# A change to a kernel

A Trainium2 kernel in Tile. Each change is traced through the code before it is run; then its result is given, and at the end why.

## The inputs

From the reference program:

~~~python
D_MODEL = 1024
BATCH = 1
SEQ = 512
DEPTH = 2
EPS = 1e-6
SSD_HEAD_DIM = 64
SSD_INNER = D_MODEL
SSD_HEADS = SSD_INNER // SSD_HEAD_DIM
SSD_GROUPS = 2
SSD_STATE = 128
SSD_CONV = 4
SSD_CHUNK = 128
SSD_XBC = SSD_INNER + 2 * SSD_GROUPS * SSD_STATE
MLA_HEADS = D_MODEL // 128
MLA_NOPE = 128
MLA_ROPE = 64
MLA_V = 128
MLA_Q_LORA = D_MODEL // 2
MLA_KV_LORA = D_MODEL // 4
MLA_QBLOCK = 128
ROPE_THETA = 10000.0
GDN_HEAD_K = 128
GDN_HEAD_V = 128
GDN_V_HEADS = D_MODEL // GDN_HEAD_V
GDN_QK_HEADS = GDN_V_HEADS // 2
GDN_CONV = 4
GDN_CHUNK = 64
GDN_QK = GDN_QK_HEADS * GDN_HEAD_K
GDN_VW = GDN_V_HEADS * GDN_HEAD_V
GDN_QKV = 2 * GDN_QK + GDN_VW
N_BRANCH = 3
D_FF = 4 * D_MODEL
IN_SIZES = (SSD_INNER, SSD_XBC, SSD_HEADS, MLA_Q_LORA, MLA_KV_LORA, MLA_ROPE,
            GDN_QKV, GDN_VW, GDN_V_HEADS, GDN_V_HEADS, N_BRANCH * D_MODEL)
kernel_name = 'hybrid_ssd_mla_gdn_parallel_block'
~~~

The reference program's inputs, by name, type and shape:

~~~text
x: float32 [1, 512, 1024]
positions: int32 [1, 512]
norm1_g: float32 [2, 1024]
w_in: float32 [2, 1024, 9568]
ssd_conv_w: float32 [2, 4, 1536]
ssd_conv_b: float32 [2, 1536]
ssd_dt_bias: float32 [2, 16]
ssd_a_log: float32 [2, 16]
ssd_d: float32 [2, 16]
ssd_norm_g: float32 [2, 1024]
mla_q_norm_g: float32 [2, 512]
mla_w_uq: float32 [2, 512, 1536]
mla_kv_norm_g: float32 [2, 256]
mla_w_ukv: float32 [2, 256, 2048]
gdn_conv_w: float32 [2, 4, 2048]
gdn_dt_bias: float32 [2, 8]
gdn_a_log: float32 [2, 8]
gdn_norm_g: float32 [2, 128]
w_ssd_out: float32 [2, 1024, 1024]
w_mla_out: float32 [2, 1024, 1024]
w_gdn_out: float32 [2, 1024, 1024]
w_out: float32 [2, 1024, 1024]
norm2_g: float32 [2, 1024]
w_up: float32 [2, 1024, 4096]
w_down: float32 [2, 4096, 1024]
final_norm_g: float32 [1024]
~~~

## The kernel

This version passes the check below. Parts that the changes do not touch are left out, as marked.

~~~python
import itertools
from contextlib import ExitStack, nullcontext
import numpy as np
import concourse.bass as bass
import concourse.tile as tile
from concourse import mybir
from concourse._compat import with_exitstack
F32 = mybir.dt.float32
F32R = mybir.dt.float32r
BF16 = mybir.dt.bfloat16
I32 = mybir.dt.int32
AF = mybir.ActivationFunctionType
ALU = mybir.AluOpType
AX = mybir.AxisListType
PSUM = bass.MemoryType.PSUM
DRAM = bass.MemoryType.DRAM
P = 128
S = 512
T = S // P
D = 1024
KD = D // P
EPS = 1e-6
O_SZ, O_XBC, O_DT, O_CQ, O_CKV, O_KR = 0, 1024, 2560, 2576, 3088, 3344
O_GQ, O_GK, O_GV, O_GZ, O_GB, O_GA, O_GATE = 3408, 3920, 4432, 5456, 6480, 6488, 6496
NF = 352
NBLK = 5
HALVES = (slice(0, S // 2), slice(S // 2, S))
PARAMS = ('gdn_conv_w', 'ssd_conv_w', 'ssd_conv_b', 'norm1_g', 'ssd_norm_g', 'mla_q_norm_g', 'mla_kv_norm_g',
          'gdn_norm_g', 'norm2_g')
ROWS = ('ssd_dt_bias', 'gdn_dt_bias', 'ssd_a_log', 'gdn_a_log')
# ... lines 31 to 46 left out
def hybrid_kernel(ctx, tc, a, out, depth=2, taps=None):
# ... lines 48 to 50 left out
    def mk(pl, shape, dt, tag, bufs=None):
        return pl.tile(shape, dt, tag=tag, name=f"{tag}_{next(uid)}", bufs=bufs)
    def tap(name, ap):
        if taps and name in taps:
            sync.dma_start(taps[name], ap)
    def f32(ap):
        return ap.bitcast(F32)
    def bc_mid(ap, n):
        sh = list(ap.shape)
        return ap.unsqueeze(1).to_broadcast([sh[0], n] + sh[1:])
    def bc_last(ap, n):
        sh = list(ap.shape)
        return ap.unsqueeze(len(sh)).to_broadcast(sh + [n])
    cst = ctx.enter_context(tc.tile_pool(name="cst", bufs=1))
    sp = ctx.enter_context(tc.tile_pool(name="sp", bufs=1))
    wp = ctx.enter_context(tc.tile_pool(name="wp", bufs=4))
    lp = ctx.enter_context(tc.tile_pool(name="lp", bufs=1))
    ps_acc = ctx.enter_context(tc.tile_pool(name="ps_acc", bufs=4, space=PSUM))
    ps_sm = ctx.enter_context(tc.tile_pool(name="ps_sm", bufs=3, space=PSUM))
    dr = ctx.enter_context(tc.tile_pool(name="dr", bufs=1, space=DRAM))
    def acc_bank():
        return mk(ps_acc, [P, 512], F32, "acc")
    def y_bank():
        return mk(ps_sm, [P, 512], F32, "yt", 1)
    def sm_bank():
        return mk(ps_sm, [P, 512], F32, "sm")
# ... lines 77 to 79 left out
    def blk(i):
        return ct[:, i * P : (i + 1) * P]
# ... lines 82 to 91 left out
    def load_constants():
        sync.dma_start(ct[:, P : NBLK * P], cm[:, P : NBLK * P])
        sync.dma_start(inv_c, cm[:, (NBLK + 2) * P : (NBLK + 2) * P + 2])
        dve.tensor_copy(id_b, ident)
# ... lines 96 to 121 left out
    def split_half(raw, hold=None, first=True):
        n = raw.shape[1]
        hi, lo = hold or (mk(wp, [P, n], F32R, "whi"), mk(wp, [P, n], F32R, "wlo"))
        with tc.high_priority() if first else nullcontext():
            act.copy(hi, raw)
            dve.tensor_tensor(lo, raw, f32(hi), ALU.subtract)
        return hi, lo
    def weights_raw(w2d, c0, n, k0, kt):
        raw = mk(wp, [P, kt * n], F32, "wraw", 2)
        sync.dma_start(raw.rearrange("p (k n) -> p k n", n=n),
                       w2d[k0 * P : (k0 + kt) * P, c0 : c0 + n].rearrange("(k p) n -> p k n", p=P))
        return raw
    def weights(w2d, c0, n, K, hold=None, raw0=None):
        kt = min(1024 // n, K // P)
        step = 512 // n
        for k0 in range(0, K // P, kt):
            given = raw0 is not None and k0 == 0
            raw = raw0 if given else weights_raw(w2d, c0, n, k0, kt)
            for q in range(0, kt, step):
                hi, lo = split_half(raw[:, q * n : (q + step) * n], hold and hold[k0 + q], not given)
                v = lambda x: x.rearrange("p (k n) -> p k n", n=n)
                yield k0 + q, v(hi), v(lo)
    def mm3(o, ah, al, bh, bl, start, stop, more=False):
        pe.matmul(o, ah, bh, start=start, stop=False, skip_group_check=more)
        pe.matmul(o, ah, bl, start=False, stop=False, skip_group_check=more)
        pe.matmul(o, al, bh, start=False, stop=stop, skip_group_check=more)
    def dense_F(gen, cols, K, xh, xl, mid=None, banks=None, after=None):
        pss = banks or [acc_bank() for _ in cols]
        last = K // P - 1
        if mid:
            gen = list(gen)
            for i, hf in enumerate(HALVES):
                for ps, c in zip(pss, cols):
                    for k0, wh, wl in gen:
                        for k in range(wh.shape[1]):
                            kk = k0 + k
                            mm3(ps[:, hf], wh[:, k, c], wl[:, k, c], xh[kk][:, hf], xl[kk][:, hf], kk == 0, kk == last)
                if i == 0:
                    mid()
            return pss
        for k0, wh, wl in gen:
            for ps, c in zip(pss, cols):
                for k in range(wh.shape[1]):
                    a_, b_ = wh[:, k, c], wl[:, k, c]
                    mm3(ps[: a_.shape[1], :], a_, b_, xh[k0 + k], xl[k0 + k], k0 + k == 0, k0 + k == last)
            if after:
                after()
        return pss
    def tiles(n):
        return [slice(i, i + P) for i in range(0, n, P)]
    def dense_T(gen, n, K, xh, xl, evac, cols=lambda w: w, hook=None):
        pss = [acc_bank()[:, :n] for _ in range(T)]
        last = K // P - 1
        def part(w, ts):
            k0, wh, wl = w
            for t in ts:
                tok = slice(t * P, (t + 1) * P)
                for k in range(wh.shape[1]):
                    kk = k0 + k
                    mm3(pss[t], xh[kk][:, tok], xl[kk][:, tok], cols(wh[:, k, :]), cols(wl[:, k, :]), kk == 0, kk == last)
# ... lines 182 to 193 left out
    def split_act(hi, lo, src):
        with tc.high_priority(30):
            act.copy(hi, src)
            dve.tensor_tensor(lo, src, f32(hi), ALU.subtract)
    def split_gain(hi, lo, ps, g):
        act.activation(hi, ps, AF.Copy, scale=g)
        dve.scalar_tensor_tensor(lo, ps, g, f32(hi), ALU.mult, ALU.subtract)
    def rsq(o, ss, scale, eps, exp=None):
        dve.tensor_scalar(o, ss, scale, eps, ALU.mult, ALU.add)
        pool.tensor_tensor(o, o, (exp if exp is not None else nhalf)[:, : o.shape[1]], ALU.pow)
    def silu2(o, x):
        act.activation(o, x, AF.Tanh, scale=0.5)
        dve.scalar_tensor_tensor(o, o, 1.0, x, ALU.add, ALU.mult)
    def hilo_tags(pl, base, n=KD, w=S):
        return ([mk(pl, [P, w], F32R, f"{base}h{k}") for k in range(n)],
                [mk(pl, [P, w], F32R, f"{base}l{k}") for k in range(n)])
    def square(o, x, pl, tag, bufs=2):
        jk = mk(pl, [P, 512], F32, tag, bufs)
        act.activation(jk, x, AF.Square, accum_out=o)
    def row_scale(ss):
        rs = mk(sp, [P, 1], F32, "nrs", 4)
        dve.tensor_tensor(rs, ss[:, 0:1], ss[:, 1:2], ALU.add)
        rsq(rs, rs, 1.0 / D, EPS)
        return rs
    def norm_half(i, xs, ssq, gcol, pl, hs, ls, tag="xr", bufs=4):
        xr = []
        for t in (2 * i, 2 * i + 1):
            rs = row_scale(ssq[t])
            xr.append(mk(pl, [P, D], F32, tag, bufs))
            dve.tensor_scalar(xr[-1], xs[t], rs, None, ALU.mult)
        for k in range(0, KD, 2):
            ps = sm_bank()
            for j in range(4):
                kk = k + j // 2
                pe.transpose(ps[:, j * P : (j + 1) * P], xr[j % 2][:, kk * P : (kk + 1) * P], ident)
            for j in range(2):
                split_gain(hs[k + j][:, HALVES[i]], ls[k + j][:, HALVES[i]], ps[:, j * 256 : (j + 1) * 256], gcol(k + j))
    def load_params(ly, rows=True):
        pc = mk(sp, [P, 163], F32, "pc", 2)
        sync.dma_start(pc, a["pcols"][ly])
        prow = mk(sp, [P, 48], F32, "prow", 2)
        if rows:
            load_rows(prow, ly)
        return pc, prow
    def load_rows(prow, ly):
        sync.dma_start(prow, a["prows"][ly].partition_broadcast(P))
    def front_raw(ly, q):
        raw = mk(wp, [P, 2 * NF], F32, "wraw", 2)
        sync.dma_start(raw, a["w_front"][ly, q])
        return raw
    def front_weights(ly, raws):
        res = []
        for q in range(KD // 2):
            given = q < len(raws)
            raw = raws[q] if given else front_raw(ly, q)
            for i in range(2):
                hold = [mk(lp, [P, NF], F32R, "mix", 8) for _ in range(2)] if q < 2 else None
                res.append(split_half(raw[:, i * NF : (i + 1) * NF], hold, not given))
        return res
    h_pool = ExitStack()
    hpl = h_pool.enter_context(tc.tile_pool(name="hp", bufs=1, reuse_waits="tile"))
    xpl = hpl
    xt = mk(hpl, [P, T, D], F32, "h")
    xsrc = a["x"][0]
    warm = y_bank()
    for i in range(16):
        pe.matmul(warm[:, :P], ident, ident, start=True, stop=True)
    ssq = []
    for t in range(T):
        if t == 2:
            params = load_params(0, False)
        ss = mk(sp, [P, 2], F32, "nss", 4)
        for i in range(2):
            if t == 2 and i == 1:
                raws0 = [front_raw(0, q) for q in range(2)]
            hf = slice(i * 512, (i + 1) * 512)
            sync.dma_start(xt[:, t, hf], xsrc[t * P : (t + 1) * P, hf])
            if t == i == 1:
                jk = mk(hpl, [P, 512], F32, "hj", 2)
                dve.scalar_tensor_tensor(jk, xt[:, t, hf], 1.0, xt[:, t, hf], ALU.mult, ALU.mult, accum_out=ss[:, i : i + 1])
            else:
                square(ss[:, i : i + 1], xt[:, t, hf], hpl, "hj")
        ssq.append(ss)
    xh, xl = hilo_tags(lp, "x")
    norm_half(0, [xt[:, t] for t in range(T)], ssq, lambda k: params[0][:, 124 + k : 125 + k], hpl, xh, xl)
    for ly in range(depth):
        w_in = a["w_in"][ly]
        pc, prow = params
        gconv = lambda j, c: pc[:, j * 16 + c : j * 16 + c + 1]
        sconv = lambda j, c: pc[:, 64 + j * 12 + c : 64 + j * 12 + c + 1]
        col = lambda i: pc[:, 112 + i : 113 + i]
        sconv_b, g_n1, g_ssd, g_q, g_kv, g_gdn, g_n2, c_d = 0, 12, 20, 28, 32, 34, 35, 43
        fw = front_weights(ly, [] if ly else raws0)
        ck_tok = [mk(lp, [P, 256], F32, f"yh{4 + t}") for t in range(T)]
        kr_tok = mk(lp, [P, T, P], F32, "yl4")
        sv = mk(lp, [P, T, 32], F32, "yl5")
        def front(ts):
            pss = [acc_bank()[:, :NF] for _ in ts]
            for k, (wh, wl) in enumerate(fw):
                for t, ps in zip(ts, pss):
                    tok = slice(t * P, (t + 1) * P)
                    mm3(ps, xh[k][:, tok], xl[k][:, tok], wh, wl, k == 0, k == KD - 1)
            for t, ps in zip(ts, pss):
                act.copy(ck_tok[t], ps[:, :256])
                dve.tensor_copy(kr_tok[:, t].rearrange("p (i n) -> p i n", i=2), bc_mid(ps[:, 256:320], 2))
                dve.tensor_copy(sv[:, t], ps[:, 320:])
        front((0, 1))
        norm_half(1, [xt[:, t] for t in range(T)], ssq, lambda k: col(g_n1 + k), xpl, xh, xl)
        if ly == 0:
            load_constants()
            load_rows(prow, 0)
# ... lines 305 to 307 left out
        ml = mp.enter_context(tc.tile_pool(name="ml", bufs=1, reuse_waits="tile"))
        if ly == 0:
            rope_tables(ml)
        cum = mk(sp, [P, T, 24], F32, "cum")
        d_c, d_p = (mk(dr, [T, 24 * P], F32, n, 2) for n in ("d_c", "d_p"))
        d_r = mk(dr, [2, S], F32, "d_r", 2)
        def step_sizes():
# ... lines 315 to 319 left out
            act.activation(e1, e1, AF.Exp, scale=-1.0)
            s1 = w24("sps")
            dve.tensor_scalar(s1, e1, 2.0, None, ALU.add)
            dve.reciprocal(s1, s1)
            dve.tensor_tensor(s1, s1, e1, ALU.mult)
            s2 = w24("spq")
            dve.tensor_tensor(s2, s1, s1, ALU.mult)
            dve.tensor_scalar(e1, s2, 1.0 / 15.0, None, ALU.mult)
            for n in (13, 11, 9, 7, 5, 3):
                dve.scalar_tensor_tensor(e1, e1, 1.0 / n, s2, ALU.add, ALU.mult)
            dve.scalar_tensor_tensor(e1, e1, 1.0, s1, ALU.add, ALU.mult)
            dve.tensor_scalar(v, v, 0.0, None, ALU.max)
            spl = w24("spl")
            dve.scalar_tensor_tensor(spl, e1, 2.0, v, ALU.mult, ALU.add)
            aexp = mk(sp, [P, 24], F32, "aexp")
            act.activation(aexp, prow[:, 24:48], AF.Exp)
            g24 = mk(sp, [P, T, 24], F32, "g24")
            dve.scalar_tensor_tensor(g24, spl, -1.0, bc_mid(aexp, T), ALU.mult, ALU.mult)
            ps = sm_bank()
            g24f = g24.rearrange("p t n -> p (t n)")
            for i, m in enumerate((incl, gt, ones)):
                pe.matmul(ps[:, i * 96 : (i + 1) * 96], m, g24f, start=True, stop=True)
            dve.tensor_copy(cum.rearrange("p t n -> p (t n)"), ps[:, :96])
            pc_ = sm_bank()
            pe.transpose(pc_[:96, :P], cum.rearrange("p t n -> p (t n)"), ident)
            rows = mk(ml, [96, P], F32, "crow")
            act.copy(rows, pc_[:96, :P])
            sync.dma_start(d_c.rearrange("t (n l) -> (t n) l", l=P), rows)
            prows = mk(ml, [96, P], F32, "crowe")
            act.activation(prows, pc_[:96, :P], AF.Exp)
            sync.dma_start(d_p.rearrange("t (n l) -> (t n) l", l=P), prows)
            dec = mk(sp, [P, 3, T, 24], F32, "dec")
            act.activation(dec.rearrange("p i t n -> p (i t n)"), ps[:, :288], AF.Exp)
            ndec = mk(sp, [P, T, 8], F32, "ndec")
            dve.tensor_scalar(ndec, dec[:, 0, :, 16:24], -1.0, None, ALU.mult)
            beta = mk(sp, [P, T, 8], F32, "beta")
            act.activation(beta, sv[:, :, 24:32], AF.Tanh, scale=0.5)
            dve.tensor_scalar(beta, beta, 0.5, 0.5, ALU.mult, ALU.add)
            dtq = mk(sp, [P, T, 16], F32, "dtq")
            dve.tensor_scalar(dtq, spl[:, :, 0:16], 0.25, None, ALU.mult)
            dsk = mk(sp, [P, 8], F32, "dsk")
            dve.tensor_scalar(dsk, pc[:, 112 + c_d : 120 + c_d], 0.25, None, ALU.mult)
            tap("spl", spl)
            tap("dec", dec)
            tap("beta", beta)
            return dec, ndec, beta, dtq, dsk
        def seg_exp(o, t, h0):
            of = o.rearrange("p i l -> p (i l)")
            sync.dma_start(of, d_c[t, h0 * P : (h0 + 4) * P].partition_broadcast(P))
            for i in range(4):
                act.activation(o[:, i], o[:, i], AF.Relu, scale=-1.0, bias=cum[:, t, h0 + i : h0 + i + 1])
            act.activation(of, of, AF.Exp, scale=-1.0)
        mixed = [None] * KD
        def out_proj(w2d, br, yh, yl, pl, part=range(4), after=None, make=None):
            for dp in part:
                tg = []
                for j, ps in enumerate(dense_F(weights(w_in, O_GATE + br * D + dp * 256, 256, D), tiles(256), D, xh, xl, after=after)):
                    t_ = make(dp, j) if make else mk(pl, [P, S], F32, "cva", 2)
                    act.activation(t_, ps, AF.Tanh, scale=0.5)
                    tg.append(t_)
                for j, ps in enumerate(dense_F(weights(w2d, dp * 256, 256, D), tiles(256), D, yh, yl, after=after)):
                    d = 2 * dp + j
                    if mixed[d] is None:
                        mixed[d] = mk(lp, [P, S], F32, "mix", 8)
                        dve.scalar_tensor_tensor(mixed[d], tg[j], 1.0, ps, ALU.add, ALU.mult)
                    else:
                        dve.scalar_tensor_tensor(tg[j], tg[j], 1.0, ps, ALU.add, ALU.mult)
                        dve.tensor_tensor(mixed[d], mixed[d], tg[j], ALU.add)
        def latent(pl, tok, width, gi, nm):
            nk = width // P
            ss = mk(sp, [P, T], F32, "lss")
            for t in range(T):
                jk = mk(ml, [P, width], F32, "pn3", 2)
                act.activation(jk, tok[t], AF.Square, accum_out=ss[:, t : t + 1])
            rs = mk(sp, [P, T], F32, "lrs")
            rsq(rs, ss, 1.0 / width, EPS)
            for t in range(T):
                dve.tensor_scalar(tok[t], tok[t], rs[:, t : t + 1], None, ALU.mult)
            hs, ls = hilo_tags(pl, nm, nk)
            for k in range(nk):
                ps = sm_bank()
                for t in range(T):
                    pe.transpose(ps[:, t * P : (t + 1) * P], tok[t][:, k * P : (k + 1) * P], ident)
                split_gain(hs[k], ls[k], ps, col(gi + k))
            return hs, ls
        cqh, cql = hilo_tags(ml, "cq", 4)
        cq_sq = []
        def query_latent(i):
            for j, ps in enumerate(dense_F(weights(w_in, O_CQ + 256 * i, 256, D), tiles(256), D, xh, xl)):
                k = 2 * i + j
                split_gain(cqh[k], cql[k], ps, col(g_q + k))
                cq_sq.append(mk(ml, [P, S], F32, "pn3", 2))
                act.activation(cq_sq[-1], ps, AF.Square)
                if k:
                    dve.tensor_tensor(cq_sq[0], cq_sq[0], cq_sq[k], ALU.add)
        def rope(src):
            sw_ = mk(lp, [P, S], F32, "mix", 8)
            for i in range(4):
                sync.dma_start(sw_[32 * i : 32 * i + 32], src[32 * (i ^ 1) : 32 * (i ^ 1) + 32])
            ta = mk(lp, [P, S], F32, "mix", 8)
            dve.tensor_tensor(ta, src, cosT, ALU.mult)
            dve.tensor_tensor(sw_, sw_, sinT, ALU.mult)
            dve.tensor_tensor(ta, ta, sw_, ALU.add)
            return ta
        query_latent(0)
        ps = sm_bank()
        for t in range(T):
            pe.transpose(ps[:, t * P : (t + 1) * P], kr_tok[:, t], ident)
        kd = mk(lp, [P, S], F32, "mix", 8)
        act.copy(kd, ps)
        kpe = rope(kd)
# ... lines 431 to 433 left out
        act.copy(kps[:64], kpe[:64])
        dve.tensor_tensor(kps[64:], kpe[64:], f32(kph[64:]), ALU.subtract)
        query_latent(1)
        ckh, ckl = latent(lp, ck_tok, 256, g_kv, "ck")
        ps = sm_bank()
        for t in range(T):
# ... lines 440 to 448 left out
        scale = (128 + 64) ** -0.5
        yh, yl = [None] * KD, [None] * KD
        for hp in range(4):
            def q_weights():
                for k0 in (0, 2):
                    raw = mk(wp, [P, 768], F32, "wraw", 2)
                    sync.dma_start(raw.rearrange("p (k n) -> p k n", k=2),
                                   a["mla_w_uq"][ly][k0 * P : (k0 + 2) * P, hp * 384 : (hp + 1) * 384].rearrange("(k p) n -> p k n", p=P))
                    for k in range(2):
                        rv = raw[:, k * 384 : (k + 1) * 384].rearrange("p (h n) -> p h n", h=2)
# ... lines 459 to 463 left out
                        act.copy(pv(hi), rv[:, :, P:])
                        dve.tensor_tensor(nv(lo), rv[:, :, :P], f32(nv(hi)), ALU.subtract)
                        dve.tensor_tensor(pv(lo), rv[:, :, P:], f32(pv(hi)), ALU.subtract)
                        yield k0 + k, hi.unsqueeze(1), lo.unsqueeze(1)
            *pq, pp = dense_F(q_weights(), tiles(384), 512, cqh, cql)
            def head_tiles(pss, nm, c=None):
                res = []
                for ps in pss:
                    hi = mk(ml, [P, S], F32R, nm + "h", 3)
                    lo = mk(ml, [P, S], F32R, nm + "l", 3)
                    if c is None:
                        split_act(hi, lo, ps)
                    else:
                        act.mul(hi, ps, c)
                        dve.scalar_tensor_tensor(lo, ps, c, f32(hi), ALU.mult, ALU.subtract)
                    res.append((hi, lo))
                return res
            qs = head_tiles(pq, "q", scale)
            qp = mk(ml, [P, S], F32, "qp")
            act.mul(qp, pp, scale)
            qr = rope(qp)
            qd = mk(lp, [P, S], F32, "mix", 8)
            for i in range(2):
                sync.dma_start(qd[64 * i : 64 * i + 64], qr[64 * (1 - i) : 64 * (1 - i) + 64])
            qps = [mk(ml, [P, S], F32R, f"qps{j}") for j in range(2)]
            for j in range(2):
                half, other = (slice(64 * i, 64 * i + 64) for i in (j, 1 - j))
                act.copy(qps[j][half], qr[half])
                dve.tensor_tensor(qpl[j][half], qr[half], f32(qps[j][half]), ALU.subtract)
                act.copy(qps[j][other], qd[other])
            wkv = list(weights(a["mla_w_ukv"][ly], hp * 512, 512, 256))
            with tc.high_priority(30):
                ks = head_tiles(dense_F(wkv, [slice(0, P), slice(256, 256 + P)], 256, ckh, ckl), "k")
            vs = []
            for j in range(2):
                if hp % 2 == 0:
                    v2 = [mk(ml, [P, S], F32R, nm, 2) for nm in ("vh", "vl")]
                elif hp == 1:
                    v2 = [mk(lp, [P, S], F32R, f"y{e}{6 + j}") for e in "hl"]
                else:
                    v2 = [mk(ml, [P, S], F32R, f"cq{e}{j}") for e in "hl"]
                vs.append([x.rearrange("p (t n) -> p t n", t=T) for x in v2])
            def ev(t, ps):
                for j in range(2):
                    split_act(*(x[:, t, :] for x in vs[j]), ps[:, j * P : (j + 1) * P])
            vcols = lambda w: w.rearrange("p (h n) -> p h n", h=2)[:, :, P:]
            dense_T(wkv, 256, 256, ckh, ckl, ev, vcols)
            for j in range(2):
# ... lines 512 to 514 left out
                for t in range(T):
# ... lines 516 to 534 left out
                    dve.tensor_scalar(pt_[:, :n], pt_[:, :n], sm, None, ALU.mult)
                    pn.append(pt_)
                po = y_bank()
                for kbs in ((0,), (1,), (3, 2)):
# ... lines 539 to 544 left out
                    if len(kbs) == 1:
                        th = mk(lp, [P, n], F32R, "mix", 8)
                        tl = mk(lp, [P, n], F32R, "mix", 8)
                        split_act(th, tl, ps[:, :n])
                        parts = [(kbs[0], kbs[0] * P, 0)]
                    else:
                        th, tl = pts
                        split_act(th[:, P:], tl[:, P:], ps[:, :n])
# ... lines 553 to 568 left out
        def conv_silu(ps, taps_, bias, o):
            acc = mk(lp, [P, S], F32, f"ckl{next(convs) % 2}")
            with tc.high_priority():
                if bias is None:
                    act.activation(acc, ps, AF.Copy, scale=taps_[3])
                else:
                    act.activation(acc, ps, AF.Identity, scale=taps_[3], bias=bias)
                for d in (1, 2, 3):
                    dve.scalar_tensor_tensor(acc[:, d:], ps[:, : S - d], taps_[3 - d], acc[:, d:], ALU.mult, ALU.add)
                silu2(o, acc)
        def silu_T(pl, c0, o):
            dense_T(weights(w_in, c0, 512, D), 512, D, xh, xl, lambda t, ps: silu2(o[:, t, :], ps))
        bp = ExitStack()
        br = bp.enter_context(tc.tile_pool(name="br", bufs=1, reuse_waits="tile"))
        def ssd_group(g, yh, yl):
            h0 = 8 * g
            xf, xd, z = (mk(br, [P, T, 512], F32, "tok", 5) for _ in range(3))
            bt, ctl = (mk(br, [P, S], F32, "ft", 6) if g else mk(lp, [P, S], F32, f"ckh{i}") for i in range(2))
            btok = mk(br, [P, T, P], F32, "kt", 2)
            def conv(ps, c, o):
                conv_silu(ps, [sconv(j, c) for j in range(4)], col(sconv_b + c), o)
# ... lines 590 to 680 left out
        def gconv_silu(ps, c, o):
            conv_silu(ps, [gconv(j, c) for j in range(4)], None, o)
        def key_tiles(c0, after=None):
            res = [mk(br, [P, S], F32, "ft", 6) for _ in range(2)]
            for i, ps in enumerate(dense_F(weights(w_in, O_GQ + c0 * P, 256, D), tiles(256), D, xh, xl, after=after)):
                gconv_silu(ps, c0 + i, res[i])
            return res
        def gdn_decays():
            for u in range(2):
                for t in range(T):
                    e = mk(br, [P, 4, P], F32, "eE", 4)
                    seg_exp(e, t, 16 + 4 * u)
                    sync.dma_start(d_e[u, t], e)
# ... lines 694 to 753 left out
        def gdn_inverse(ms, blocks):
            X = mk(br, [P, 2, 4 * T, 64], F32, "tok", 5)
# ... lines 756 to 790 left out
            def last_doubling(i):
                up_, back = (divmod(n, 2) if 0 <= n < 4 else None for n in (i, i - 1))
                if up_:
                    u, n = up_
# ... lines 795 to 812 left out
        def gdn_unit(u, kT, ork, cc, cd, Yt, yh, yl):
# ... lines 814 to 816 left out
            for i in range(2):
                sq = mk(br, [P, S], F32, "ft4", 2)
                act.activation(sq, qT[i], AF.Square)
                for t in range(T):
                    pe.matmul(pss[:, i * T + t : i * T + t + 1], sq[:, t * P : (t + 1) * P], ones[:, 0:1], start=True, stop=True)
            ssq = mk(sp, [P, 2, T], F32, "gss", 2)
            dve.tensor_scalar(ssq.rearrange("p i t -> p (i t)"), pss[:, :8], 4.0 * EPS, None, ALU.add)
            rq = mk(sp, [P, 2, T], F32, "grq", 2)
            pool.tensor_tensor(rq.rearrange("p i t -> p (i t)"), ssq.rearrange("p i t -> p (i t)"), nhalf[:, :8], ALU.pow)
            ktok = [mk(br, [P, T, P], F32, "kt", 2) for i in range(2)]
            for i in range(2):
# ... lines 828 to 833 left out
            for i in range(2):
                for j, pj in enumerate(dense_F(weights(w_in, O_GV + (4 * u + 2 * i) * P, 256, D), tiles(256), D, xh, xl)):
                    h = 2 * i + j
                    vf = mk(br, [P, S], F32, "ft4", 2)
# ... lines 838 to 847 left out
            for t in range(T):
                tok = slice(t * P, (t + 1) * P)
                Y = Yt[:, t]
# ... lines 851 to 872 left out
                if t < T - 1:
# ... lines 874 to 880 left out
                    if t == 0:
                        act.copy(sn, pS)
                    else:
                        for h in range(4):
                            dve.scalar_tensor_tensor(hv(sn)[:, h], hv(st)[:, h], hdec(2, t, h), hv(pS)[:, h], ALU.mult, ALU.add)
# ... lines 886 to 889 left out
                if t > 0:
# ... lines 891 to 894 left out
                    for h in range(4):
                        dve.scalar_tensor_tensor(hv(o)[:, h], hv(pq)[:, h], hdec(0, t, h), hv(o)[:, h], ALU.mult, ALU.add)
                else:
                    act.copy(o, po)
                st = sn
# ... lines 900 to 913 left out
            for c in range(4):
                k = 4 * u + c
                ps = y_bank()
                for t in range(T):
                    pe.transpose(ps[:, t * P : (t + 1) * P], gz[:, t, c * P : (c + 1) * P], ident)
                split_gain(yh[k], yl[k], ps, col(g_gdn))
                tap(f"ygdn{k}", f32(yh[k]))
        ys = [], []
        d_e = mk(dr, [2, T, P, 4, P], F32, "d_e", 2)
        ssd_group(0, *ys)
        gdn_decays()
        out_proj(a["w_mla_out"][ly], 1, *y_mla, br, (0, 1))
        ssd_group(1, *ys)
        out_proj(a["w_mla_out"][ly], 1, *y_mla, br, (2, 3))
        d_n, d_x, d_y = (mk(dr, [2, 16, 4, 32, 32], F32, n, 2) for n in ("d_n", "d_x", "d_y"))
        mats = [gdn_matrix(u) for u in range(2)]
        blocks = gdn_blocks()
        steps = gdn_inverse([m[4] for m in mats], blocks)
        rows = itertools.count()
        def between():
            if next(rows) >= 24 and steps:
                steps.pop(0)()
        out_proj(a["w_ssd_out"][ly], 0, *ys, br, after=between)
        yg = hilo_tags(lp, "y")
        for u in range(2):
            gdn_unit(u, *mats[u], *yg)
        bp.close()
        h_pool = ExitStack()
        hpl = h_pool.enter_context(tc.tile_pool(name="hp", bufs=1, reuse_waits="tile"))
        last = ly == depth - 1
        ssq = [mk(sp, [P, 2], F32, "nss", 4) for _ in range(T)]
        def seven_weights(pl, w2d, r0):
            b = {}
            def plus(o, x, y):
                for q in (slice(0, 1024), slice(1024, 2048)):
                    dve.tensor_tensor(o[:, q], x[:, q], y[:, q], ALU.add)
            def after(c):
                i, j = ((0, 0), (0, 1), (1, 1), (1, 0))[c]
                b[i, j] = mk(pl, [P, 4 * 512], F32, f"wr{i}{j}")
                rows, cols = (slice(o + 512 * e, o + 512 * (e + 1)) for o, e in ((r0, i), (0, j)))
                sync.dma_start(b[i, j].rearrange("p (k n) -> p k n", k=4), w2d[rows, cols].rearrange("(k p) n -> p k n", p=P))
                if c == 1:
                    b["p1"] = mk(pl, [P, 4 * 512], F32, "wp1")
                    plus(b["p1"], b[0, 0], b[0, 1])
                if c == 2:
                    plus(b[0, 1], b[0, 1], b[1, 1])
            return b, after
        def seven(pl, ops, b, sq=None, before_last=None, fin=None, nf=4, pre=None):
            x, z = ([acc_bank() for _ in range(2)] for _ in range(2))
            def product(ps, n, raw, start, i, j, op, done):
                w = []
                if pre:
                    pre(n)
                for k in range(4):
                    w.append(split_half(raw(k)))
                    if done == 2 and sq:
                        continue
                    for t in range(2):
                        mul(ps, n, w, k, t, start)
                for t in range(2):
                    if done == 2 and sq:
                        for k in range(4):
                            mul(ps, n, w, k, t, start)
                    r = 2 * i + t
                    hs_ = h[:, r, j * 512 : (j + 1) * 512]
                    with tc.high_priority():
                        dve.tensor_tensor(hs_, hs_, ps[t], op)
                    if done and sq:
                        square(sq[r][:, j : j + 1], hs_, pl, "fs", 3 if nf == 4 else 2)
                        if done == 2 and fin:
                            fin(r)
            def mul(ps, n, w, k, t, start):
                ah, al = (o[:, k % 2 * 256 + t * P : k % 2 * 256 + (t + 1) * P] for o in ops[n][k // 2])
                mm3(ps[t], ah, al, *w[k], start and k == 0, k == 3, not start)
            b11, p3, b21, b22, p1 = (b[n] for n in ((0, 0), (0, 1), (1, 0), (1, 1), "p1"))
            halves = [mk(pl, [P, 2 * S], F32, "f", nf) for _ in range(2)]
            for q, o in enumerate(halves):
                cs = slice(q * 1024, (q + 1) * 1024)
                dve.tensor_tensor(o, p1[:, cs], b22[:, cs], ALU.add)
            p2 = lambda k: halves[k // 2][:, k % 2 * 512 : k % 2 * 512 + 512]
            of = lambda o: lambda k: o[:, k * 512 : (k + 1) * 512]
            product(x, "a11", of(b11), True, 0, 0, ALU.add, 0)
            product([sm_bank() for _ in range(2)], "a12", of(b21), True, 0, 0, ALU.add, 1)
            p4 = p1
            def plus4(q):
                cs = slice(q * 1024, (q + 1) * 1024)
                dve.tensor_tensor(p4[:, cs], halves[q], b21[:, cs], ALU.add)
            product(x, "s2", p2, False, 0, 1, ALU.subtract, 0)
            product(z, "s1", of(p1), True, 1, 1, ALU.add, 0)
            plus4(0)
            product(x, "s3", of(p3), False, 1, 1, ALU.subtract, 1)
            plus4(1)
            product(z, "s4", of(b22), False, 0, 1, ALU.add, 1)
            if before_last:
                before_last()
            product(x, "a22", of(p4), False, 1, 0, ALU.add, 2)
        with tc.tile_pool(name="wo", bufs=1, reuse_waits="tile") as wo:
            slots = {(0, 0): (wo, "wr00"), (0, 1): (hpl, "h"), (1, 0): (wo, "wr10"), (1, 1): (wo, "f"),
                     (2, 0): (wo, "wr01"), (2, 1): (wo, "wr11"), (3, 0): (wo, "f"), (3, 1): (wo, "f")}
            def gate_tile(dp, j):
                pl, tag = slots[dp, j]
                return mk(pl, [P, S], F32, tag, 2 if tag == "f" else 1)
            out_proj(a["w_gdn_out"][ly], 2, *yg, wo, make=gate_tile)
            h = mk(hpl, [P, T, D], F32, "h")
            for t in range(T):
                sync.dma_start(h[:, t, :], xsrc[t * P : (t + 1) * P, :])
            hts = [h[:, t] for t in range(T)]
            b, after = seven_weights(wo, a["w_out"][ly], 0)
            for c in (0, 3, 1, 2):
                after(c)
            ops = {}
            pair = lambda ts: [(ts[0], ts[1]), (ts[2], ts[3])]
            for n, pl, tags in (("a11", lp, ("ckh0", "ckl0", "ckh1", "ckl1")), ("s3", wo, ("s3h0", "s3l0", "s3h1", "s3l1"))):
                ops[n] = pair([mk(pl, [P, S], F32R, tag) for tag in tags])
            (fh, fl), (yh, yl) = hilo_tags(lp, "x", 6), hilo_tags(lp, "y")
            for i, n in enumerate(("a12", "s2", "s1")):
                ops[n] = [(fh[2 * i + e], fl[2 * i + e]) for e in range(2)]
            for i, n in enumerate(("s4", "a22")):
                ops[n] = [(yh[2 * i + e], yl[2 * i + e]) for e in range(2)]
            def put(n, d, s):
                hi, lo = (x[:, d % 2 * 256 : d % 2 * 256 + 256] for x in ops[n][d // 2])
                act.mul(hi, s, 0.5)
                dve.scalar_tensor_tensor(lo, s, 0.5, f32(hi), ALU.mult, ALU.subtract)
            def comb(x, y, op):
                s = mk(wo, [P, 256], F32, "fc", 8)
                dve.tensor_tensor(s, x, y, op)
                return s
            t0, t1 = ([m[:, hf] for m in mixed] for hf in HALVES)
            held = []
            def forms(n):
                for d in range(4):
                    if n == "a11":
                        put("a11", d, t0[d])
                        put("s3", d, comb(t0[d], t1[d], ALU.subtract))
                    if n == "a12":
                        put("a12", d, t0[d + 4])
                    if n == "s2":
                        s = comb(t1[d], t1[d + 4], ALU.subtract)
                        s2 = comb(s, t0[d], ALU.subtract)
                        put("s2", d, s2)
                        held.append((s, s2))
                    if n == "s1":
                        s, s2 = held[d]
                        put("s1", d, s)
                        put("s4", d, comb(t0[d + 4], s2, ALU.add))
                    if n == "a22":
                        put("a22", d, t1[d + 4])
            nf = []
            def n2(i, pl, *tag):
                if not nf:
                    nf.extend(hilo_tags(lp, "x"))
                norm_half(i, hts, ssq, lambda k: col(g_n2 + k), pl, *nf, *tag)
            seven(wo, ops, b, ssq, lambda: n2(0, wo, "f", 2), nf=2, pre=forms)
            xh, xl = nf
        h_ssq = [mk(sp, [P, 2], F32, "nss", 4) for _ in range(T)]
        if not last:
            params = load_params(ly + 1)
            hd = mk(dr, [S, D], F32, "hd")
        def finish(t, gb):
            if last:
                rs = row_scale(h_ssq[t])
                for i in range(2):
                    hs_ = h[:, t, i * 512 : (i + 1) * 512]
                    dve.scalar_tensor_tensor(hs_, hs_, rs, gb[:, i * 512 : (i + 1) * 512], ALU.mult, ALU.mult)
                    sync.dma_start(out[0][t * P : (t + 1) * P, i * 512 : (i + 1) * 512], hs_)
            else:
                sync.dma_start(hd[t * P : (t + 1) * P, :], h[:, t, :])
        with tc.tile_pool(name="ff", bufs=1, reuse_waits="tile") as fp:
            fk = lambda x: x.rearrange("p (k n) -> p k n", k=2)
            def up(qd, after):
                (yh, yl), mx = hilo_tags(lp, "y"), [mk(lp, [P, S], F32R, "mix", 8) for _ in range(8)]
                fx = [mk(fp, [P, S], F32R, f"fx{i}") for i in range(4)]
                ops = {}
                for i, n in enumerate(("a11", "a12", "a22", "s1")):
                    ops[n] = [(yh[2 * i + e], yl[2 * i + e]) for e in range(2)]
                ops["s2"], ops["s3"] = ([(mx[4 * i + 2 * e], mx[4 * i + 2 * e + 1]) for e in range(2)] for i in range(2))
                ops["s4"] = [(fx[2 * e], fx[2 * e + 1]) for e in range(2)]
                def put(n, e, src):
                    split_act(*(fk(x) for x in ops[n][e]), src)
                def comb(n, e, x, y, op):
                    s = fk(mk(fp, [P, S], F32, "fs", 3))
                    dve.tensor_tensor(s, x, y, op)
                    put(n, e, s)
                    return s
                fs = []
                for c in range(4):
                    f = mk(fp, [P, 2 * S], F32, "f", 4)
                    mid = (lambda: n2(1, fp, "f", 4)) if qd == c == 0 else None
                    banks = None
                    if qd > 0 and c < 2:
                        banks = [sm_bank(), sm_bank() if c else y_bank()]
                    for j, ps in enumerate(dense_F(weights(a["w_up"][ly], qd * 1024 + c * 256, 256, D), tiles(256), D, xh, xl, mid, banks)):
                        act.activation(f[:, j * S : (j + 1) * S], ps, AF.Relu)
                    act.activation(f, f, AF.Square)
                    t0, t1 = (fk(f)[:, :, hf] for hf in HALVES)
                    fs.append((t0, t1))
                    if c < 2:
                        put("a11", c, t0)
                        comb("s3", c, t0, t1, ALU.subtract)
                    else:
                        e = c - 2
                        put("a12", e, t0)
                        s = comb("s1", e, fs[e][1], t1, ALU.subtract)
                        s = comb("s2", e, s, fs[e][0], ALU.subtract)
                        comb("s4", e, t0, s, ALU.add)
                        put("a22", e, t1)
                    after(c)
                return ops
            def down_weights(qd):
                return seven_weights(fp, a["w_down"][ly], qd * D)
            def ends(qd):
                if qd < 3:
                    return None, None, None
                gb = None
                if last:
                    gb = mk(fp, [P, D], F32, "f", 4)
                    sync.dma_start(gb, a["final_norm_g"].partition_broadcast(P))
                fin = lambda r: finish(r, gb)
                def before_last():
                    for t in range(2):
                        fin(t)
                    if not last:
                        norm_half(0, hts, h_ssq, lambda k: params[0][:, 124 + k : 125 + k], fp, *nx, "f", 4)
                return h_ssq, before_last, fin
            for qd in range(4):
                b, after = down_weights(qd)
                ops = up(qd, after)
                if qd == 3 and not last:
                    nx = hilo_tags(lp, "x")
                seven(fp, ops, b, *ends(qd))
        if not last:
            xpl = h_pool.enter_context(tc.tile_pool(name="xp", bufs=1, reuse_waits="tile"))
            xt, ssq, xsrc = h, h_ssq, hd
            xh, xl = nx
    h_pool.close()
_INS = ['x', 'positions', 'w_in', 'mla_w_uq', 'mla_w_ukv', 'w_ssd_out', 'w_mla_out', 'w_gdn_out', 'w_out', 'w_up',
        'w_down', 'final_norm_g']
def lay_out(inputs):
    v = {n: np.asarray(x) for n, x in inputs.items()}
    res = {n: np.ascontiguousarray(v[n]) for n in _INS}
    depth = v["w_in"].shape[0]
    cols = np.concatenate([v[n].reshape(depth, -1, P) for n in PARAMS]
                          + [np.repeat(v["ssd_d"], 64, axis=1).reshape(depth, -1, P)], axis=1)
    res["pcols"] = np.ascontiguousarray(cols.transpose(0, 2, 1))
    res["prows"] = np.concatenate([v[n] for n in ROWS], axis=1)
    parts = ((O_CKV, 256), (O_KR, 64), (O_DT, 16), (O_GA, 8), (O_GB, 8))
    w = np.concatenate([v["w_in"][:, :, c : c + n] for c, n in parts], axis=2)
    w = w.reshape(depth, KD // 2, 2, P, NF).transpose(0, 1, 3, 2, 4)
    res["w_front"] = np.ascontiguousarray(w).reshape(depth, KD // 2, P, 2 * NF)
    res["cmats"] = shape_constants()
    return res
def kernel(**inputs):
# ... lines 1166 to 1169 left out
    for name, v in lay_out(inputs).items():
        arrays[f"in_{name}_dram"] = v
        args[name] = nc.dram_tensor(f"in_{name}_dram", v.shape, mybir.dt.from_np(v.dtype), kind="ExternalInput").ap()
    out = nc.dram_tensor("out_0_dram", (1, S, D), F32, kind="ExternalOutput").ap()
    with tile.TileContext(nc) as tc:
        hybrid_kernel(tc, args, out)
    r = run_bass_kernel_spmd(nc, [arrays], core_ids=[0])
    return r.results[0]["out_0_dram"]
~~~

## The check

Each version is built for the chip and then run in the instruction-level simulator with its race detector on. The run must end, and the outputs must be finite and agree with the reference within bounds. A version can fail by a data race, a semaphore race, a deadlock, NaN or inf, wrong values, a read of memory that it has not written, or a refusal by the build. The simulator fills memory that was never written with NaN and refuses most reads of bytes that still belong to an earlier tile. Tile gives a tile its slot at its first write; tiles of one tag take their slots in the order in which the code first writes them, while other ready work may be reordered; a deadlock over slots is found when the kernel is built.

## Change 1, to the kernel above

~~~diff
--- before.py
+++ after.py
@@ -370,10 +370,10 @@
                 act.activation(o[:, i], o[:, i], AF.Relu, scale=-1.0, bias=cum[:, t, h0 + i : h0 + i + 1])
             act.activation(of, of, AF.Exp, scale=-1.0)
         mixed = [None] * KD
-        def out_proj(w2d, br, yh, yl, pl, part=range(4), after=None, make=None):
+        def out_proj(w2d, br, yh, yl, pl, part=range(4), after=None, make=None, gate_banks=lambda: None):
             for dp in part:
                 tg = []
-                for j, ps in enumerate(dense_F(weights(w_in, O_GATE + br * D + dp * 256, 256, D), tiles(256), D, xh, xl, after=after)):
+                for j, ps in enumerate(dense_F(weights(w_in, O_GATE + br * D + dp * 256, 256, D), tiles(256), D, xh, xl, None, gate_banks(), after)):
                     t_ = make(dp, j) if make else mk(pl, [P, S], F32, "cva", 2)
                     act.activation(t_, ps, AF.Tanh, scale=0.5)
                     tg.append(t_)
@@ -958,7 +958,7 @@
                 if c == 2:
                     plus(b[0, 1], b[0, 1], b[1, 1])
             return b, after
-        def seven(pl, ops, b, sq=None, before_last=None, fin=None, nf=4, pre=None):
+        def seven(pl, ops, b, sq=None, before_last=None, fin=None, nf=4, pre=None, mid=None):
             x, z = ([acc_bank() for _ in range(2)] for _ in range(2))
             def product(ps, n, raw, start, i, j, op, done):
                 w = []
@@ -993,8 +993,10 @@
             p2 = lambda k: halves[k // 2][:, k % 2 * 512 : k % 2 * 512 + 512]
             of = lambda o: lambda k: o[:, k * 512 : (k + 1) * 512]
             product(x, "a11", of(b11), True, 0, 0, ALU.add, 0)
+            if mid:
+                mid()
             product([sm_bank() for _ in range(2)], "a12", of(b21), True, 0, 0, ALU.add, 1)
-            p4 = p1
+            p4 = mk(pl, [P, 4 * 512], F32, "wr00") if mid else p1
             def plus4(q):
                 cs = slice(q * 1024, (q + 1) * 1024)
                 dve.tensor_tensor(p4[:, cs], halves[q], b21[:, cs], ALU.add)
@@ -1008,12 +1010,12 @@
                 before_last()
             product(x, "a22", of(p4), False, 1, 0, ALU.add, 2)
         with tc.tile_pool(name="wo", bufs=1, reuse_waits="tile") as wo:
-            slots = {(0, 0): (wo, "wr00"), (0, 1): (hpl, "h"), (1, 0): (wo, "wr10"), (1, 1): (wo, "f"),
-                     (2, 0): (wo, "wr01"), (2, 1): (wo, "wr11"), (3, 0): (wo, "f"), (3, 1): (wo, "f")}
+            slots = {(0, 0): (wo, "wr00"), (0, 1): (hpl, "h"), (1, 0): (wo, "wr10"), (1, 1): (wo, "wp1"),
+                     (2, 0): (wo, "wr01"), (2, 1): (wo, "wr11"), (3, 0): (wo, "fs"), (3, 1): (wo, "fs")}
             def gate_tile(dp, j):
                 pl, tag = slots[dp, j]
-                return mk(pl, [P, S], F32, tag, 2 if tag == "f" else 1)
-            out_proj(a["w_gdn_out"][ly], 2, *yg, wo, make=gate_tile)
+                return mk(pl, [P, S], F32, tag, 2 if tag == "fs" else 1)
+            out_proj(a["w_gdn_out"][ly], 2, *yg, wo, (0, 1, 2), make=gate_tile)
             h = mk(hpl, [P, T, D], F32, "h")
             for t in range(T):
                 sync.dma_start(h[:, t, :], xsrc[t * P : (t + 1) * P, :])
@@ -1025,11 +1027,13 @@
             pair = lambda ts: [(ts[0], ts[1]), (ts[2], ts[3])]
             for n, pl, tags in (("a11", lp, ("ckh0", "ckl0", "ckh1", "ckl1")), ("s3", wo, ("s3h0", "s3l0", "s3h1", "s3l1"))):
                 ops[n] = pair([mk(pl, [P, S], F32R, tag) for tag in tags])
-            (fh, fl), (yh, yl) = hilo_tags(lp, "x", 6), hilo_tags(lp, "y")
-            for i, n in enumerate(("a12", "s2", "s1")):
-                ops[n] = [(fh[2 * i + e], fl[2 * i + e]) for e in range(2)]
-            for i, n in enumerate(("s4", "a22")):
-                ops[n] = [(yh[2 * i + e], yl[2 * i + e]) for e in range(2)]
+            def mid():
+                out_proj(a["w_gdn_out"][ly], 2, *yg, wo, (3,), make=gate_tile, gate_banks=lambda: [sm_bank() for _ in range(2)])
+                (fh, fl), (yh, yl) = hilo_tags(lp, "x"), hilo_tags(lp, "y", 2)
+                for i, n in enumerate(("a12", "s2", "s1")):
+                    ops[n] = [(fh[2 * i + e], fl[2 * i + e]) for e in range(2)]
+                for i, n in enumerate(("s4", "a22")):
+                    ops[n] = [(fh[6 + i], fl[6 + i]), (yh[i], yl[i])]
             def put(n, d, s):
                 hi, lo = (x[:, d % 2 * 256 : d % 2 * 256 + 256] for x in ops[n][d // 2])
                 act.mul(hi, s, 0.5)
@@ -1038,32 +1042,36 @@
                 s = mk(wo, [P, 256], F32, "fc", 8)
                 dve.tensor_tensor(s, x, y, op)
                 return s
-            t0, t1 = ([m[:, hf] for m in mixed] for hf in HALVES)
+            half = lambda i: lambda d: mixed[d][:, HALVES[i]]
+            t0, t1 = half(0), half(1)
             held = []
             def forms(n):
                 for d in range(4):
-                    if n == "a11":
-                        put("a11", d, t0[d])
-                        put("s3", d, comb(t0[d], t1[d], ALU.subtract))
-                    if n == "a12":
-                        put("a12", d, t0[d + 4])
-                    if n == "s2":
-                        s = comb(t1[d], t1[d + 4], ALU.subtract)
-                        s2 = comb(s, t0[d], ALU.subtract)
-                        put("s2", d, s2)
-                        held.append((s, s2))
-                    if n == "s1":
-                        s, s2 = held[d]
-                        put("s1", d, s)
-                        put("s4", d, comb(t0[d + 4], s2, ALU.add))
-                    if n == "a22":
-                        put("a22", d, t1[d + 4])
+                    with tc.high_priority() if d > 1 and n in ("a12", "s2") else nullcontext():
+                        form(n, d)
+            def form(n, d):
+                if n == "a11":
+                    put("a11", d, t0(d))
+                    put("s3", d, comb(t0(d), t1(d), ALU.subtract))
+                if n == "a12":
+                    put("a12", d, t0(d + 4))
+                if n == "s2":
+                    s = comb(t1(d), t1(d + 4), ALU.subtract)
+                    s2 = comb(s, t0(d), ALU.subtract)
+                    put("s2", d, s2)
+                    held.append((s, s2))
+                if n == "s1":
+                    s, s2 = held[d]
+                    put("s1", d, s)
+                    put("s4", d, comb(t0(d + 4), s2, ALU.add))
+                if n == "a22":
+                    put("a22", d, t1(d + 4))
             nf = []
             def n2(i, pl, *tag):
                 if not nf:
                     nf.extend(hilo_tags(lp, "x"))
                 norm_half(i, hts, ssq, lambda k: col(g_n2 + k), pl, *nf, *tag)
-            seven(wo, ops, b, ssq, lambda: n2(0, wo, "f", 2), nf=2, pre=forms)
+            seven(wo, ops, b, ssq, lambda: n2(0, wo, "f", 2), nf=2, pre=forms, mid=mid)
             xh, xl = nf
         h_ssq = [mk(sp, [P, 2], F32, "nss", 4) for _ in range(T)]
         if not last:
~~~

### Trace

1. Hunks in order.
- `out_proj` gains `gate_banks`, passed as `banks` to the gate `dense_F`; `mid=None`, `after` positional.
- `seven` gains `mid`, called after the `a11` product; `p4` becomes a new `wr00` tile when `mid` is set.
- `slots`: (1,1) moves to `wp1`, (3,0) and (3,1) to `fs` with 2 bufs; the first `out_proj` runs dp 0 to 2.
- `mid()` runs dp 3 with gate banks from `sm`, then makes the operand tiles in tags `xh0..7`, `xl0..7`, `yh0..1`, `yl0..1`.
- `t0`, `t1` become functions; `form` for d > 1 of `a12` and `s2` gets high priority.

2. Arguments. `dense_F(gen, cols, K, xh, xl, mid, banks, after)` receives `None, gate_banks(), after` in that order. The default returns None, so earlier callers still take `acc_bank()`. Inside `mid`, `yh, yl` are locals, and `xh, xl` in `out_proj` are still the norm-1 tiles, since `xh, xl = nf` comes after `seven`.

3. Tag `acc`, 4 slots. `x, z` are four tiles, but a slot is given at first write. Write order: `x[0]`, `x[1]` (a11), then the two banks of dp 3's projection, then `z` (s1). At the dp 3 projection, two slots hold `x` and two are free once dp 2's banks are read by `scalar_tensor_tensor(tg[j], tg[j], 1.0, ps, ...)`. `z` needs the dp 3 banks released; their readers need only `tg` and the matmuls, both before s1. Had the gate also drawn on `acc`, it would compete for those two slots; `gate_banks` moves it off.

4. Tag `sm`, 3 bufs in `ps_sm`, `yt` 1. With `acc` that is 4 + 3 + 1 = 8 banks, unchanged. Gate banks G0, G1 take two slots; a12's first bank takes the third, its second needs G0, released by `act.activation(t_, ps, AF.Tanh, scale=0.5)`. That activation needs an `fs` slot, examined next.

5. Tag `fs` in `wo`, 2 bufs. `square` uses `3 if nf == 4 else 2`, so 2 with `nf=2`, and [P, 512] f32 matches [P, S]. Write order: tg(3,0), tg(3,1), then the first `square` (a12 has done=1; a11 has done=0 and makes none). The squares wait for the tg readers, ending at `tensor_tensor(mixed[d], mixed[d], tg[j], ALU.add)` for d = 6, 7. Those depend on dp 3's matmuls only, and a12's d = 2, 3 forms need the same adds anyway. No edge points back.

6. Tags `wr00`, `wr10`, `wr01`, `wr11`, `wp1`, `h`, one buf each. Each gate tile is freed by its `mixed` add in dp 0 to 2, before the `b` DMA, the `h` DMA or `plus(b["p1"], ...)` that follows in that tag. `wp1`: tg(1,1) at 2 KiB, then `b["p1"]` at 8 KiB; the slot is sized to the larger, 8 KiB as before. Tag `f` now holds `halves` then `xr`, both [P, 1024].

7. New `p4` in `wr00`. Can it get the slot? `b11` = `b[0, 0]` is read by `plus(b["p1"], b[0, 0], b[0, 1])` and by a11's four `split_half` calls, all before `plus4(0)`. `plus4(0)` writes columns 0:1024, `plus4(1)` 1024:2048, and a22 reads k·512 for k = 0..3 after both. Values are `halves[q] + b21`, as before. `p1` is only read now. In the `ff` call `mid` is None and `p4 = p1` stands.

8. Does any form read `mixed` too early? a11 and s3 read `mixed[0..3]`, finished in dp 0, 1. a12 runs `pre("a12")` after `mid()` and reads `mixed[4..7]`; 6 and 7 get their last add inside `mid`, earlier in program order, so the read follows the write. `mixed[d]` is never None here, the MLA branch set all eight.

9. Operand map. a12: fh/fl 0, 1; s2: 2, 3; s1: 4, 5. s4 (i=0): `(fh[6], fl[6]), (yh[0], yl[0])`; a22 (i=1): `(fh[7], fl[7]), (yh[1], yl[1])`. `put` indexes `ops[n][d // 2]` with column `d % 2 * 256`; `mul` reads `ops[n][k // 2]` at `k % 2 * 256 + t * P`. d = 0..3 fills all four halves, and no tile serves two names. `ops[n]` is looked up when the product runs, after `mid` filled it. New `xh0` needs the old `xh0` released: its last reader is dp 3's gate matmul. New `yh0` needs `yg`'s: last reader dp 3's projection matmul. Both precede a12 on the tensor queue.

10. The critical slot: `nf = hilo_tags(lp, "x")`, written in `before_last`, ahead of the a22 product in program order. Tag `xh7` order: old `xh[7]`, `fh[7]`, `nf` hi[7].
- `fh[7]` is first written by `put("a22", 0, ...)` in `pre("a22")`, inside the last `product`.
- `before_last()` runs before it: `n2(0, wo, "f", 2)` calls `norm_half(0, ...)`, whose k = 6 trip runs `split_gain(hs[k + j]..., ls[k + j]...)` for j = 0, 1, writing `nf` hi[6], hi[7], lo[6], lo[7].
- So in write order `nf` hi[7] comes before `fh[7]`. The order above is wrong and reads: old `xh[7]`, `nf` hi[7], `fh[7]`.
- The tag has one slot (`lp` bufs=1, `hilo_tags` passes none). `nf` hi[7] takes it, and `fh[7]` must wait for its release.
- `nf` becomes `xh, xl`; its readers are the `w_up` matmuls of all four qd, and its second half is written by `n2(1, fp, "f", 4)`, which reads `hts[2]`, `hts[3]` and `ssq[2]`, `ssq[3]`.
- Rows 2, 3, columns 0:512 of `h` are finished by `product(x, "a22", of(p4), False, 1, 0, ALU.add, 2)`, and `ssq[r][:, 0:1]` is written there. That product's k = 0, 1 matmuls read `fh[7]`, `fl[7]`.
- Cycle: `put("a22", 0)` waits for the `xh7` slot; the slot is released after `up` reads `nf` hi[7]; those reads of tokens 256:512 need `n2(1)`; `n2(1)` needs the a22 result; a22 needs `put("a22", 0)`.

11. Does the passing code meet this? There a22 used `yh[2], yh[3]`, and `fh` covered only 0..5, all read by s1 at the latest. `y` tags are next written in `up`, after a22. The clash is new. For `xh6`: `fh[6]` is written in `form("s1")` and read by s4 before `before_last`, so `nf` hi[6] follows cleanly. The same cycle holds for `xl7`.

12. Priority and space. `high_priority` moves ready work only and cannot swap first writes within a tag; were `fh[7]` first, no cycle would form, but the code's write order fixes it second. No tag grows, so space is unchanged. Bodies left out (`gdn_unit` and others) lie outside the cycle.

13. Weighing. Steps 2 to 9 close. Step 10 gives a slot cycle on `xh7` and `xl7` in layer 0, independent of timing, and slot deadlocks are found at build. It precedes any run, so values and races are never reached. The expected outcome is a deadlock reported when the kernel is built.

Verdict before the run: it deadlocks (chance of passing: 7 in 100).

### Result

The version deadlocked.

~~~text
DeadlockException: Deadlock detected!
Tile wraw_1812_8377 (needed by I-8378, InstDMACopy from kernel.py::131) is waiting for a slot of tag 'wraw' of pool 'wp' (bufs=2); all of that tag's slots are held by wraw_1789_8199, wraw_1794_8209.
Tile whi_1790_8201 (needed by I-8203, InstTensorCopy from kernel.py::126) is waiting for a slot of tag 'whi' of pool 'wp' (bufs=4); all of that tag's slots are held by whi_1741_8109, whi_1743_8113, whi_1745_8117, whi_1747_8121.
Tile xh7_1643_7741 (needed by I-8101, InstActivation from kernel.py::1039) is waiting for a slot of tag 'xh7' of pool 'lp' (bufs=1); all of that tag's slots are held by xh7_1724_8044.
If the tiles on a line above must be live at the same time, raise bufs= for their tag or give some of them another tag.
  line 1182, in kernel: with tile.TileContext(nc) as tc:
~~~

## Trying a fix

Step 10 found it. `xh7_1643` is `fh[7]`, refused to `act.mul` in `put` while `xh7_1724`, the `nf` tile, holds the only slot. The `wraw` and `whi` lines are weights queued behind the blocked a22. A repair must keep a22's operands out of the `x` tags.

~~~diff
--- before.py
+++ after.py
@@ -1033,6 +1033,6 @@
                 for i, n in enumerate(("a12", "s2", "s1")):
                     ops[n] = [(fh[2 * i + e], fl[2 * i + e]) for e in range(2)]
-                for i, n in enumerate(("s4", "a22")):
-                    ops[n] = [(fh[6 + i], fl[6 + i]), (yh[i], yl[i])]
+                ops["s4"] = list(zip(fh[6:], fl[6:]))
+                ops["a22"] = list(zip(yh, yl))
             def put(n, d, s):
                 hi, lo = (x[:, d % 2 * 256 : d % 2 * 256 + 256] for x in ops[n][d // 2])
~~~

s4 now takes `fh[6]`, `fh[7]`, written in `form("s1")` and last read by the s4 product, both ahead of `before_last`; so `nf` comes third in every `x` tag it shares. a22 takes the `y` pairs 0 and 1, whose tags are next written in `up`. No tile, slot or byte is added. What remains is a fault hidden by the deadlock, in the moved gate banks or the new `p4`; steps 3 to 8 found none. Chance of passing: 90 in 100.

The patched version passed the check.

The run confirms that the build finds no slot cycle and that values and races pass; no run tested the change's other hunks alone, and the patched version was not run on a chip. The patch cures the fault and gives up no part of the change. "A repair must keep a22's operands out of the `x` tags" is too strong: writing them before `before_last()` would also break the cycle, as step 12 implies. No other printed place needs mending.

## Why change 1 failed

Tile gives a one-slot tag to its tiles in the order of their first writes, so a tile whose release depends on work that needs a later tile of the tag closes a cycle. The rule comes from the check's statement of slots, and the cycle from the code.

In the passing kernel a22 lived in `yh[2]`, `yh[3]`, and `fh` stopped at 5, so no `x` tile was first written after `nf` and needed by a22.

On a chip. The build stops while the instructions are being ordered, so no program exists and nothing reaches a chip.

The trace in hindsight. The prediction was right. Step 10 decided it, by placing the first write in `before_last` ahead of the one in `pre("a22")`; step 12 rightly said that priority cannot swap them.

The `xl7` cycle of step 11 is not named in the message but follows the same lines, and the patched version removes it too. The deciding steps, 10 to 12, rest on no left-out line.

To carry over. When a change places an operand in a one-slot tag, order the tag's tiles by their first write, not by the `tile()` call, including writes made in hooks such as `before_last`. Then check that the tile which takes the slot first is not released only after work that needs the later tile. In a tag of several slots the same check applies once all of them are held.
